# A change to a kernel

A Trainium2 kernel in Tile for eight cores. Each change is traced through the code before it is run; then its result is given, and at the end why.

## The inputs

From the reference program:

~~~python
D_MODEL = 1024
BATCH = 1
SEQ = 2048
DEPTH = 1
D_DN = 512
DN_HEADS = 4
DN_HEAD_DIM = 128
CONV_WIDTH = 4
CHUNK = 64
D_ATT = 512
ATT_HEADS = 8
ATT_HEAD_DIM = 64
DILATED_PATTERNS = ((128, 1), (512, 4), (2048, 16))
N_BUCKETS = 32
MAX_DISTANCE = 2048
D_MIX = D_DN + D_ATT
D_IN = 4 * D_DN + 2 * DN_HEADS + 4 * D_ATT
EPS = 1e-6
kernel_name = "hybrid_deltanet_dilated_attention_layer"
_drawn_inputs = setup_float32
def setup_float32(seed: int = 0) -> dict:
    key = jax.random.key(0)
    ks = jax.random.split(key, 11)
    x = jax.random.normal(ks[0], (BATCH, SEQ, D_MODEL), jnp.float32)
    norm_w = 1.0 + 0.1 * jax.random.normal(ks[1], (DEPTH, D_MODEL), jnp.float32)
    w_in = jax.random.normal(ks[2], (DEPTH, D_MODEL, D_IN), jnp.float32) * (D_MODEL ** -0.5)
    conv_w = jax.random.normal(ks[3], (DEPTH, CONV_WIDTH, 3 * D_DN), jnp.float32) * (CONV_WIDTH ** -0.5)
    a_log = jnp.log(jax.random.uniform(ks[4], (DEPTH, DN_HEADS), jnp.float32, minval=1.0, maxval=16.0))
    dt = jnp.exp(jax.random.uniform(ks[5], (DEPTH, DN_HEADS), jnp.float32,
                                    minval=math.log(1e-3), maxval=math.log(1e-1)))
    dt_bias = dt + jnp.log(-jnp.expm1(-dt))
    dn_norm_w = 1.0 + 0.1 * jax.random.normal(ks[6], (DEPTH, DN_HEAD_DIM), jnp.float32)
    q_norm_w = 1.0 + 0.1 * jax.random.normal(ks[7], (DEPTH, ATT_HEAD_DIM), jnp.float32)
    k_norm_w = 1.0 + 0.1 * jax.random.normal(ks[8], (DEPTH, ATT_HEAD_DIM), jnp.float32)
    rel_bias = 0.5 * jax.random.normal(ks[9], (ATT_HEADS, N_BUCKETS), jnp.float32)
    w_out = jax.random.normal(ks[10], (DEPTH, D_MIX, D_MODEL), jnp.float32) * (D_MIX ** -0.5)
    return {"x": x, "norm_w": norm_w, "w_in": w_in, "conv_w": conv_w, "a_log": a_log,
            "dt_bias": dt_bias, "dn_norm_w": dn_norm_w, "q_norm_w": q_norm_w,
            "k_norm_w": k_norm_w, "rel_bias": rel_bias, "w_out": w_out}
def setup_float32(seed=0):
    import zlib
    import numpy as np
    out = dict(_drawn_inputs(seed))
    spreads = {}
    factors = {'q_norm_w': 8.0, 'k_norm_w': 8.0}
    for name, (base, spread) in spreads.items():
        noise = np.random.default_rng([zlib.crc32(name.encode()), seed]).standard_normal(out[name].shape)
        drawn = base * np.exp(spread * noise) if base else spread * noise
        out[name] = __import__('jax').numpy.asarray(drawn.astype(out[name].dtype))
    for name, factor in factors.items():
        out[name] = (out[name] * factor).astype(out[name].dtype)
    return out
def setup_inputs():
    return {k: jnp.asarray(v).astype(jnp.bfloat16) for k, v in setup_float32(0).items()}
~~~

## The kernel

This version passes the check below.

~~~python
import math
import numpy as np
import ml_dtypes
from concourse import mybir
import concourse.bass as bass
from concourse.kernels.custom_comms.mesh import (
    tile_mesh_allgather_device,
    tile_mesh_alltoall_device,
)
from concourse.replica_groups import get_cc_xor_peer_info
BF = mybir.dt.bfloat16
F32 = mybir.dt.float32
A = mybir.AluOpType
AF = mybir.ActivationFunctionType
AX = mybir.AxisListType
ET = mybir.EngineType
G8 = [list(range(8))]
NEG = -1.0e30
DBG = False
def input_shard_spec():
    return {}
def _t5_bucket(dist):
    max_exact = 16
    d = np.maximum(dist, 1).astype(np.float64)
    large = max_exact + (np.log(d / max_exact) / math.log(2048 / max_exact) * 16).astype(np.int32)
    large = np.minimum(large, 31)
    return np.where(dist < max_exact, dist, large).astype(np.int32)
def _consts():
    i = np.arange(128)
    I, J = i[:, None], i[None, :]
    parts = {}
    parts["ident"] = (I == J) * 1.0
    parts["nident"] = (I == J) * -1.0
    parts["flip"] = (I + J == 127) * 1.0
    parts["tri"] = (I <= J) * 1.0
    parts["gt"] = (I > J) * 1.0
    parts["ones"] = np.ones((128, 128))
    parts["mnat"] = np.where(J >= I, NEG, 0.0)
    parts["mtr"] = np.where(J < I, -NEG, 0.0)
    parts["blk16"] = (I // 16 == J // 16) * 1.0
    parts["blk64"] = (I // 64 == J // 64) * 1.0
    parts["ipack"] = (I % 16 == np.arange(16)[None, :]) * 1.0
    for b in (16, 32, 64):
        c = np.arange(64)[None, :]
        parts[f"lm{b}"] = (((I // b) % 2 == 0) & (I // (2 * b) == c // b)) * 1.0
    u = np.arange(144)[None, :]
    parts["sel3"] = (u == 16 * (I % 8) + 15) * 1.0
    u = np.arange(132)[None, :]
    parts["sel2"] = (u == 4 * (I % 32) + 3) * 1.0
    parts["m3"] = (I // 8 == np.arange(16)[None, :]) * 1.0
    parts["m2"] = (I // 32 == np.arange(4)[None, :]) * 1.0
    row = (I % 64 < 24) * 1.0
    parts["gsel"] = np.where(I < 64, 1.0, -1.0) * row * (I % 8 == np.arange(8)[None, :])
    parts["rowp"] = np.where(I >= 64, 1.0, 0.0) * row * np.ones((1, 128))
    parts["pm12"] = -1.0 * ((I % 64) // 8 >= np.arange(1, 3)[None, :])
    parts["nid"] = -1.0 * (I == np.arange(16)[None, :])
    offs, cols, o = {}, [], 0
    for k, v in parts.items():
        offs[k] = (o, v.shape[1])
        cols.append(v)
        o += v.shape[1]
    big = np.concatenate(cols, 1).astype(ml_dtypes.bfloat16)
    t = np.arange(384)
    oh = np.zeros((33, 6, 384))
    for p, r in enumerate((1, 4, 16)):
        step = t - 127
        ok = (step >= 0) & (step <= 128)
        bk = _t5_bucket(np.clip(step, 0, 128) * r)
        f = np.zeros((33, 384))
        for x in range(384):
            if ok[x]:
                f[bk[x], x] = 1.0
            else:
                f[32, x] = NEG
        oh[:, p] = f
        rv = np.zeros((33, 384))
        rv[:, :383] = f[:, 382::-1]
        rv[32, 383] = NEG
        oh[:, 3 + p] = rv
    oh = oh.reshape(33, 6 * 384).astype(ml_dtypes.bfloat16)
    flag = np.ones((8, 4), np.float32)
    flag[0] = 0.0
    odd = np.repeat((np.arange(8) % 2).astype(np.float32)[:, None], 128, 1)
    return big, offs, oh, flag, odd
def kernel(tc, ins, outs):
    nc = tc.nc
    V, S_, T_, P_ = nc.vector, nc.scalar, nc.tensor, nc.gpsimd
    big, offs, oh_np, flag_np, odd_np = _consts()
    big_d = nc.inline_tensor(big, name="cbig")
    oh_d = nc.inline_tensor(oh_np, name="conehot")
    flag_d = nc.inline_tensor(flag_np, name="cflag")
    odd_d = nc.inline_tensor(odd_np, name="codd")
    bias_d = nc.dram_tensor("bias_skew", [1, 6 * 384], BF)
    x_in, w_in = ins["x"][0], ins["w_in"][0]
    conv_w, w_out = ins["conv_w"][0], ins["w_out"][0]
    norm_w, dn_w = ins["norm_w"][0], ins["dn_norm_w"][0]
    qn_w, kn_w = ins["q_norm_w"][0], ins["k_norm_w"][0]
    from contextlib import ExitStack
    with ExitStack() as es:
        pool = es.enter_context(tc.sbuf_pool(name="main", bufs=1))
        pp = es.enter_context(tc.psum_pool(name="ps", bufs=2))
        es1 = es.enter_context(ExitStack())
        s1 = es1.enter_context(tc.sbuf_pool(name="s1", bufs=1))
        wk = es1.enter_context(tc.sbuf_pool(name="wk1", bufs=2))
        esb = es.enter_context(ExitStack())
        s1b = esb.enter_context(tc.sbuf_pool(name="s1b", bufs=1, side="right"))
        wkb = esb.enter_context(tc.sbuf_pool(name="wk1b", bufs=2, side="right"))
        def pa(shape, dt=F32):
            return pp.tile(shape, dt, tag="a", bufs=4, name="pa")
        def pd(shape, dt=F32):
            return pp.tile(shape, dt, tag="d", bufs=4, name="pd")
        dbg_n = [0]
        def dbg(name, ap):
            if not DBG:
                return
            sh = list(ap.shape)
            d = nc.dram_tensor("dbg_" + name, sh, ap.dtype)
            nc.sync.dma_start(out=d[tuple(slice(None) for _ in sh)], in_=ap)
        pid = nc.sync.partition_id()
        pidv = nc.vector.partition_id()
        x_sb = s1.tile([128, 2, 1024], BF, name="x_sb")
        xr = pool.tile([128, 2, 1024], BF, name="xr")
        x_h = s1.tile([4, 1024], BF, name="x_h")
        flag = pool.tile([128, 1], F32, name="flag")
        V.memset(flag[:], 0.0)
        crow = s1.tile([128, 128], BF, name="crow")
        V.memset(crow[:], 0.0)
        relb = pool.tile([33, 1], BF, name="relb")
        V.memset(relb[:], 1.0)
        odd = pool.tile([128, 1], F32, name="odd")
        NW, DNW, QNW, KNW = 48, 56, 57, 58
        nc.sync.dma_start(out=x_sb[:], in_=x_in[bass.ds(pid * 256, 256), :].rearrange("(t p) d -> p t d", p=128))
        cb = pool.tile([128, big.shape[1]], BF, name="cb")
        S_.dma_start(out=cb[:, 0:128], in_=big_d[:, 0:128])
        S_.dma_start(out=cb[:, 128:], in_=big_d[:, 128:])
        nc.sync.dma_start(out=x_h[:], in_=x_in[bass.ds(((pid + 7) & 7) * 256 + 252, 4), :])
        nc.sync.dma_start(out=crow[0:48, :], in_=conv_w.rearrange("t (c p) -> (t c) p", p=128))
        S_.dma_start(out=crow[NW:NW + 8, :], in_=norm_w.rearrange("(c p) -> c p", p=128))
        S_.dma_start(out=crow[DNW:DNW + 1, :], in_=dn_w.unsqueeze(0))
        nc.sync.dma_start(out=flag[0:4], in_=flag_d[bass.ds(pid, 1), :].rearrange("o c -> c o"))
        nc.sync.dma_start(out=relb[0:32], in_=ins["rel_bias"][bass.ds(pid, 1), :].rearrange("o c -> c o"))
        nc.sync.dma_start(out=odd[:], in_=odd_d[bass.ds(pid, 1), :].rearrange("o c -> c o"))
        def C(k):
            o, n = offs[k]
            return cb[:, o:o + n]
        alog = pool.tile([128, 8], BF, name="alog")
        for j in range(2):
            P_.dma_start(out=crow[QNW:QNW + 1, 64 * j:64 * j + 64], in_=qn_w.unsqueeze(0))
            P_.dma_start(out=crow[KNW:KNW + 1, 64 * j:64 * j + 64], in_=kn_w.unsqueeze(0))
        P_.dma_start(out=alog[:, 0:4], in_=ins["a_log"][0].partition_broadcast(128))
        P_.dma_start(out=alog[:, 4:8], in_=ins["dt_bias"][0].partition_broadcast(128))
        oh = s1b.tile([33, 6 * 384], BF, name="oh")
        wr = w_in.rearrange("(k p) c -> p k c", p=128)
        w_ba = s1.tile([128, 8, 8], BF, name="w_ba")
        W = {}
        for nm, c0 in (("q", 0), ("k", 512), ("v", 1024), ("z", 1536), ("ga", 3592), ("av", 3080), ("aq", 2056), ("ak", 2568)):
            W[nm] = (s1b if nm[0] in "agz" else s1).tile([128, 8, 512], BF, name="w_" + nm)
            if nm[0] == "a":
                continue
            nc.sync.dma_start(out=W[nm][:], in_=wr[:, :, c0:c0 + 512])
            if nm == "v":
                nc.sync.dma_start(out=oh[:], in_=oh_d[:, :])
            if nm == "q":
                nc.sync.dma_start(out=w_ba[:], in_=wr[:, :, 2048:2056])
        kc = pool.tile([128, 8], F32, name="kc")
        V.memset(kc[:, 0:1], 1e-6)
        V.memset(kc[:, 2:3], math.log(0.125))
        V.memset(kc[:, 3:4], 1.0)
        V.memset(kc[:, 4:5], 0.0)
        EPS, ONE, ZERO = kc[:, 0:1], kc[:, 3:4], kc[:, 4:5]
        ss = pool.tile([128, 3], F32, name="ss")
        V.memset(ss[:], 1.0)
        hT = s1b.tile([128, 8, 260], BF, name="hT")
        cols = pool.tile([128, 64], F32, name="cols")
        dg = s1.tile([128, 48, 128], BF, name="dg")
        sendA = s1.tile([128, 8, 528], BF, name="sendA")
        recvA = pool.tile([128, 8, 528], BF, name="recvA")
        sendV = s1.tile([128, 8, 256], BF, name="sendV")
        recvV = pool.tile([128, 8, 256], BF, name="recvV")
        sendZ = s1b.tile([128, 8, 256], BF, name="sendZ")
        recvZ = pool.tile([128, 8, 256], BF, name="recvZ")
        sendB = s1b.tile([128, 8, 256], BF, name="sendB")
        recvB = pool.tile([128, 8, 256], BF, name="recvB")
        sendQ = s1b.tile([64, 8, 256], BF, name="sendQ")
        sendK = s1b.tile([64, 8, 256], BF, name="sendK")
        Qa = pool.tile([128, 2048], BF, name="Qa")
        Ka = pool.tile([128, 2048], BF, name="Ka")
        idn = C("ident")
        rhsF = [pool.tile([128, 8, 128], BF, name=f"rhsF{k}") for k in range(2)]
        for k in range(2):
            P_.tensor_copy(rhsF[k][0:64], C("gsel")[0:64].unsqueeze(2).to_broadcast([64, 8, 128]))
        LT = pool.tile([128, 3, 128], BF, name="LT")
        for k in range(2):
            P_.tensor_copy(LT[64:128, k], C("rowp")[64:128])
        P_.tensor_scalar(LT[:, 2], C("rowp"), -1.0, None, A.mult)
        pm12 = pool.tile([128, 2], F32, name="pm12")
        P_.tensor_copy(pm12[:], C("pm12"))
        with tc.manual_schedule(engines={ET.Activation}):
            S_.preload_act_table_set("natural_log_exp_and_others")
            j0 = s1.tile([128, 1024], BF, name="j0")
            for t in range(2):
                S_.activation(j0[:], x_sb[:, t], AF.Square, accum_out=ss[:, t:t + 1])
            j3 = s1.tile([4, 1024], BF, name="j3")
            V.tensor_tensor(j3[:], x_h[:], x_h[:], A.mult)
            V.reduce_sum(ss[0:4, 2:3], j3[:], axis=AX.X)
            rs = pool.tile([128, 3], F32, name="rs")
            S_.activation(rs[:], ss[:], AF.Ln, bias=EPS, scale=1.0 / 1024)
            S_.activation(rs[:], rs[:], AF.Exp, scale=-0.5)
            pc = pd([128, 128], BF)
            T_.transpose(pc[:], crow[:], idn)
            V.tensor_copy(cols[:], pc[:, 0:64])
            xs = s1.tile([128, 2, 1024], BF, name="xs")
            xhs = s1.tile([4, 1024], BF, name="xhs")
            with tc.high_priority():
                V.tensor_tensor(rs[0:4, 2:3], rs[0:4, 2:3], flag[0:4], A.mult)
                for t in range(2):
                    V.tensor_scalar(xs[:, t], x_sb[:, t], rs[:, t:t + 1], None, A.mult)
                V.tensor_scalar(xhs[:], x_h[:], rs[0:4, 2:3], None, A.mult)
                for g in range(4):
                    ph = (pd if g % 2 else pa)([128, 2, 260], BF)
                    for j in range(2):
                        ct = slice((2 * g + j) * 128, (2 * g + j) * 128 + 128)
                        for t in range(2):
                            T_.transpose(ph[:, j, 4 + 128 * t:132 + 128 * t], xs[:, t, ct], idn)
                        T_.transpose(ph[:, j, 0:4], xhs[:, ct], idn[0:4, 0:4])
                    for j in range(2):
                        kt = 2 * g + j
                        sc = cols[:, NW + kt:NW + kt + 1]
                        if g % 2:
                            S_.activation(hT[:, kt], ph[:, j], AF.Copy, scale=sc)
                        else:
                            V.tensor_scalar(hT[:, kt], ph[:, j], sc, None, A.mult)
            ea = pool.tile([128, 4], F32, name="ea")
            S_.activation(ea[:], alog[:, 0:4], AF.Exp)
            for c in range(12):
                for tap in range(4):
                    i = 12 * tap + c
                    e = (0, 1, 2, 1)[tap]
                    if e == 0:
                        S_.activation(dg[:, i], idn, AF.Copy, scale=cols[:, i:i + 1])
                    else:
                        (V if e == 1 else P_).tensor_scalar(dg[:, i], idn, cols[:, i:i + 1], None, A.mult)
            P_.memset(Ka[64:128], 0.0)
            P_.memset(Ka[64:80], 1.0)
            P_.memset(Qa[64:128], 0.0)
            pb = pd([128, 2, 8])
            for t in range(2):
                for kt in range(8):
                    T_.matmul(pb[:, t], hT[:, kt, 4 + 128 * t:132 + 128 * t], w_ba[:, kt], start=kt == 0, stop=kt == 7)
            arg = pool.tile([128, 2, 8], F32, name="arg")
            V.tensor_scalar(arg[:, :, 0:4], pb[:, :, 0:4], -1.0, None, A.mult)
            V.tensor_tensor(arg[:, :, 4:8], pb[:, :, 4:8], alog[:, 4:8].unsqueeze(1).to_broadcast([128, 2, 4]), A.add)
            ab = pool.tile([128, 2, 8], F32, name="ab")
            S_.activation(ab[:], arg[:], AF.Abs)
            S_.activation(ab[:], ab[:], AF.Exp, scale=-1.0)
            S_.activation(ab[:], ab[:], AF.Ln, bias=ONE)
            sp = pool.tile([128, 2, 8], F32, name="sp")
            V.scalar_tensor_tensor(sp[:], arg[:], 0.0, ab[:], A.max, A.add)
            gb = pool.tile([128, 4, 2, 4], F32, name="gb")
            V.tensor_scalar(gb[:, 0], sp[:, :, 0:4], -1.0, None, A.mult)
            V.scalar_tensor_tensor(gb[:, 1], sp[:, :, 4:8], -1.0, ea[:].unsqueeze(1).to_broadcast([128, 2, 4]), A.mult, A.mult)
            def proj(w, c, n0, out):
                for kt in range(8):
                    T_.matmul(out, w[:, kt, c * 128:c * 128 + 128], hT[:, kt, 1 + n0:260], start=kt == 0, stop=kt == 7)
            def conv_pair(w, pr, base):
                u = wk.tile([128, 2, 259], BF, name="u")
                for j in range(2):
                    pj = pa([128, 259])
                    proj(w, 2 * pr + j, 0, pj[:])
                    if j:
                        S_.activation(u[:, j], pj[:], AF.Copy)
                    else:
                        V.tensor_copy(u[:, j], pj[:])
                c = pd([128, 2, 256])
                for j in range(2):
                    for i in range(4):
                        T_.matmul(c[:, j], dg[:, 12 * i + base + 2 * pr + j], u[:, j, i:i + 256], start=i == 0, stop=i == 3)
                return c
            def dup(t, pr, off):
                d = t[:, 4 * pr:4 * pr + 4, off:off + 256].rearrange("p (j u) f -> p u j f", u=2)
                return d[:, 0], d[:, 1]
            pss = pd([128, 2, 2, 4])
            for a, nm in enumerate(("q", "k")):
                for pr in range(2):
                    c = conv_pair(W[nm], pr, 4 * a)
                    d0, d1 = dup(sendA, pr, 256 * a)
                    S_.activation(d0, c[:], AF.Silu)
                    P_.tensor_copy(d1, d0)
                    sq = wk.tile([128, 2, 256], BF, name="sq")
                    V.tensor_tensor(sq[:], d0, d0, A.mult)
                    for j in range(2):
                        for t in range(2):
                            T_.matmul(pss[:, a, t, 2 * pr + j:2 * pr + j + 1], sq[:, j, 128 * t:128 * t + 128], C("ones")[:, 0:1], start=True, stop=True)
            S_.preload_act_table_set("natural_log_exp_and_others")
            lnr = pool.tile([128, 2, 8], F32, name="lnr")
            S_.activation(lnr[:], pss[:].rearrange("p a t h -> p a (t h)"), AF.Ln, bias=EPS)
            for a in range(2):
                V.tensor_scalar(gb[:, 2 + a].rearrange("p t h -> p (t h)"), lnr[:, a], -0.5, -0.5 * math.log(128.0) if a == 0 else 0.0, A.mult, A.add)
            hl = pool.tile([128, 4, 2, 2, 4], BF, name="hl")
            V.tensor_copy(hl[:, :, 0], gb[:])
            V.tensor_tensor(hl[:, :, 1], gb[:], hl[:, :, 0], A.subtract)
            payv = sendA[:, :, 512:528].rearrange("p (h u) (t v) -> p u v t h", u=2, t=2)
            for u in range(2):
                V.tensor_copy(payv[:, u], hl[:].rearrange("p a b t h -> p (a b) t h"))
            tile_mesh_alltoall_device(tc, recvA[:], sendA[:], replica_groups=G8)
            for pr in range(2):
                c = conv_pair(W["v"], pr, 8)
                d0, d1 = dup(sendV, pr, 0)
                S_.activation(d0, c[:], AF.Silu)
                P_.tensor_copy(d1, d0)
                if pr == 0:
                    S_.dma_start(out=W["aq"][:], in_=wr[:, :, 2056:2568])
            tile_mesh_alltoall_device(tc, recvV[:], sendV[:], replica_groups=G8)
        es1.close()
        es2 = es.enter_context(ExitStack())
        pool0 = pool
        pool = es2.enter_context(tc.sbuf_pool(name="s2", bufs=1, reuse_waits="tile"))
        ident, flip, tri, gt, ones = C("ident"), C("flip"), C("tri"), C("gt"), C("ones")
        def bc1(ap, n):
            return ap.unsqueeze(1).to_broadcast([128, n, ap.shape[-1]])
        def bc2(ap, n):
            return ap.unsqueeze(2).to_broadcast([128, ap.shape[1], n])
        def mm(*a, **k):
            T_.matmul(*a, **k)
        Yd = pool0.tile([128, 8, 128], BF, name="Yd")
        Ydr = pool0.tile([128, 8, 128], BF, name="Ydr")
        Ya = [pool0.tile([64, 8, 128], BF, name=f"Ya{x}") for x in range(2)]
        bias = pool0.tile([128, 6, 256], BF, name="bias")
        bT, bN = bias[:, 0:3], bias[:, 3:6]
        half = (pidv & 1) * 4
        st = {}
        clk = [0.0]
        later = []
        def defer(ns, fn):
            later.append((clk[0] + ns, fn))
        def tick(ns):
            clk[0] += ns
            while True:
                due = [e for e in later if e[0] <= clk[0]]
                if not due:
                    return
                later.remove(due[0])
                due[0][1]()
        def halves(t, pr, lo):
            v = t[lo:lo + 64, 4 * pr:4 * pr + 4, :].rearrange("p (j u) f -> p u j f", u=2)
            return v[:, 0], v[:, 1]
        def proj_g(w, c, out):
            for kt in range(8):
                mm(out, w[:, kt, c * 128:c * 128 + 128], hT[:, kt, 4:260], start=kt == 0, stop=kt == 7)
                if kt % 2:
                    yield 262
        def g_z():
            for t in range(2):
                pj = pa([128, 4, 128])
                for kt in range(8):
                    mm(pj[:], hT[:, kt, 4 + 128 * t:132 + 128 * t], W["z"][:, kt], start=kt == 0, stop=kt == 7)
                    yield 213
                d = sendZ[:, :, 128 * t:128 * t + 128].rearrange("p (h u) f -> p u h f", u=2)
                S_.activation(d[:, 0], pj[:], AF.Silu)
                P_.tensor_copy(d[:, 1], d[:, 0])
            tile_mesh_alltoall_device(tc, recvZ[:], sendZ[:], replica_groups=G8)
        def g_ga():
            S_.dma_start(out=W["ak"][:], in_=wr[:, :, 2568:3080])
            S_.dma_start(out=W["av"][:], in_=wr[:, :, 3080:3592])
            for pr in range(2):
                pj = pa([128, 2, 256])
                for j in range(2):
                    yield from proj_g(W["ga"], 2 * pr + j, pj[:, j])
                for u, d in enumerate(halves(sendB, pr, 64)):
                    S_.activation(d, pj[64 * u:64 * u + 64], AF.Silu)
            S_.preload_act_table_set("natural_log_exp_and_others")
            st["nle"] = True
        def g_bias():
            brow = s1b.tile([1, 6 * 384], BF, name="brow")
            for k in range(0, 6 * 384, 512):
                w = min(512, 6 * 384 - k)
                pbk = pa([1, 512])
                mm(pbk[:, 0:w], relb[:], oh[:, k:k + w], start=True, stop=True)
                S_.activation(brow[:, k:k + w], pbk[:, 0:w], AF.Copy)
                yield 213
            nc.sync.dma_start(out=bias_d[:, :], in_=brow[:])
            nc.sync.dma_start(out=bias[:], in_=bass.AP(tensor=bias_d, offset=0, ap=[[1, 128], [384, 6], [1, 256]]))
        def g_qk(nm, sd, dst, col, a):
            def norm(pr, pj, sq):
                pn = pa([128, 2, 256])
                mm(pn[:], C("blk64"), sq[:], start=True, stop=True)
                ri = wkb.tile([128, 2, 256], F32, name="ri")
                S_.activation(ri[:], pn[:], AF.Ln, bias=EPS, scale=1.0 / 64)
                S_.activation(ri[:], ri[:], AF.Exp, scale=-0.5, bias=kc[:, 2:3] if a == 0 else ZERO)
                def scale():
                    for u, d in enumerate(halves(sd, pr, 0)):
                        p = slice(64 * u, 64 * u + 64)
                        V.scalar_tensor_tensor(d, pj[p], cols[p, col:col + 1], ri[p], A.mult, A.mult)
                    if pr:
                        tile_mesh_alltoall_device(tc, dst[0:64].rearrange("p (r f) -> p r f", r=8), sd[:], replica_groups=G8)
                defer(1500, scale)
            for pr in range(2):
                pj = pa([128, 2, 256])
                for j in range(2):
                    yield from proj_g(W[nm], 2 * pr + j, pj[:, j])
                sq = wkb.tile([128, 2, 256], BF, name="sq")
                S_.activation(sq[:], pj[:], AF.Square)
                defer(900, lambda pr=pr, pj=pj, sq=sq: norm(pr, pj, sq))
        def g_av():
            for pr in range(2):
                pj = pa([128, 2, 256])
                for j in range(2):
                    yield from proj_g(W["av"], 2 * pr + j, pj[:, j])
                for u, d in enumerate(halves(sendB, pr, 0)):
                    if u:
                        V.tensor_copy(d, pj[64 * u:64 * u + 64])
                    else:
                        S_.activation(d, pj[64 * u:64 * u + 64], AF.Copy)
            tile_mesh_alltoall_device(tc, recvB[:], sendB[:], replica_groups=G8)
            tick(1e6)
            esb.close()
        def tl(name, shape, dt=BF):
            return pool.tile(shape, dt, name=name)
        big3 = [128, 8, 128]
        alt = [0]
        def pq(shape, dt=F32):
            alt[0] ^= 1
            return (pd if alt[0] and "dn" in st else pa)(shape, dt)
        def dn():
            gl = pool.tile([128, 8, 8], BF, name="gl")
            V.tensor_copy(gl[:].rearrange("p v (r t) -> p v r t", t=2),
                          recvA[:, bass.ds(half, 4), 512:528].rearrange("p r (t v) -> p v r t", v=8))
            qk = pool.tile([128, 4, 512], BF, name="qk")
            V.tensor_copy(qk[:], recvA[:, bass.ds(half, 4), 0:512])
            def qTn(n):
                return qk[:, n // 2, (n % 2) * 128:(n % 2) * 128 + 128]
            def kTn(n):
                return qk[:, n // 2, 256 + (n % 2) * 128:256 + (n % 2) * 128 + 128]
            LBH, LBL, GH, GL_, LQH, LQL, LKH, LKL = range(8)
            grep = pool.tile([128, 8, 16, 8], BF, name="grep")
            V.tensor_copy(grep[:], gl[:].unsqueeze(2).to_broadcast([128, 8, 16, 8]))
            yield 700
            gr = [grep[:, v].rearrange("p a b -> p (a b)") for v in range(8)]
            pG = pd([128, 3, 128])
            idpm = cb[:, 0:256].rearrange("p (a b) -> p a b", a=2)
            T_.matmul(pG[:], gr[GH], bc1(tri, 3), start=True, stop=False)
            T_.matmul(pG[:], gr[GL_], bc1(tri, 3), start=False, stop=False)
            T_.matmul(pG[:, 0:2], gr[LKH], idpm, start=False, stop=False)
            T_.matmul(pG[:, 0:2], gr[LKL], idpm, start=False, stop=False)
            T_.matmul(pG[:, 0], gr[LBH], ident, start=False, stop=False)
            T_.matmul(pG[:, 0], gr[LBL], ident, start=False, stop=False)
            T_.matmul(pG[:, 2], gr[LQH], ident, start=False, stop=False)
            T_.matmul(pG[:, 2], gr[LQL], ident, start=False, stop=True)
            pg = pd([128, 4, 8])
            for k, terms in enumerate((
                    ((tri, GH), (tri, GL_), (ident, LBH), (ident, LBL), (ident, LKH), (ident, LKL)),
                    ((gt, GH), (gt, GL_), (ident, LKH), (ident, LKL)),
                    ((ones, GH), (ones, GL_)),
                    ((ident, LBH), (ident, LBL)))):
                for i, (m, v) in enumerate(terms):
                    T_.matmul(pg[:, k], m, gl[:, v], start=i == 0, stop=i == len(terms) - 1)
            h1 = pool.tile([128, 3, 128], BF, name="h1")
            V.tensor_copy(h1[:], pG[:])
            G2 = pool.tile([128, 3, 128], F32, name="G2")
            V.scalar_tensor_tensor(G2[:], h1[:], pm12[:, 0:1], pG[:], A.mult, A.add)
            h2 = pool.tile([128, 3, 128], BF, name="h2")
            V.tensor_copy(h2[:], G2[:])
            V.scalar_tensor_tensor(LT[0:64, 0:2], h2[0:64, 0:2], pm12[0:64, 1:2], G2[0:64, 0:2], A.mult, A.add)
            gp = pool.tile([128, 2, 128], BF, name="gp")
            V.scalar_tensor_tensor(gp[64:128], h2[64:128, 1:3], pm12[64:128, 1:2], G2[64:128, 1:3], A.mult, A.add)
            for k in range(2):
                V.tensor_tensor(rhsF[k][64:128], gp[64:128, k].unsqueeze(1).to_broadcast([64, 8, 128]),
                                C("gsel")[64:128].unsqueeze(2).to_broadcast([64, 8, 128]), A.mult)
            yield 3800
            st.update(kTn=kTn, qTn=qTn, qk=qk)
            while "nle" not in st:
                yield 1000
            eg = tl("eg", [128, 4, 8], F32)
            S_.activation(eg[:], pg[:], AF.Exp)
            beg, tail, glast, beta = (eg[:, k] for k in range(4))
            nbeg = tl("nbeg", [128, 8], F32)
            V.tensor_scalar(nbeg[:], beg, -1.0, None, A.mult)
            st.update(beg=nbeg, tail=tail, beta=beta)
            D_n, An, Ad = tl("D_n", big3), tl("An", big3), tl("Ad", big3)
            HS = [slice(0, 4), slice(4, 8)]
            pes = []
            for h, sl in enumerate(HS):
                pk = pa([128, 4, 128])
                for n in range(4):
                    mm(pk[:, n], kTn(4 * h + n), kTn(4 * h + n), start=True, stop=True)
                pes.append(pk)
            for sl in HS:
                pe = pd([128, 4, 128])
                mm(pe[:], ident, bc1(C("mnat"), 4), start=True, stop=False)
                mm(pe[:], LT[:, 0], rhsF[0][:, sl], start=False, stop=True)
                S_.activation(D_n[:, sl], pe[:], AF.Exp)
            Up = tl("Up", [128, 8, 16])
            V.tensor_copy(Up[:], bc1(C("ipack"), 8))
            yield 1000
            for pk, sl in zip(pes, HS):
                V.tensor_tensor(An[:, sl], pk[:], D_n[:, sl], A.mult)
                V.tensor_tensor(Ad[:, sl], An[:, sl], bc1(C("blk16"), 4), A.mult)
            yield 1300
            for it in range(15):
                for h, sl in enumerate(HS):
                    pu = pd([128, 4, 16])
                    for n in range(4):
                        mm(pu[:, n], Ad[:, 4 * h + n], Up[:, 4 * h + n], start=True, stop=True)
                    V.tensor_tensor(Up[:, sl], bc1(C("ipack"), 4), pu[:], A.subtract)
                    yield 262
            while "dn2" not in st:
                yield 500
            attT, qd, Bm, ktl = (st[k] for k in ("attT", "qd", "Bm", "ktl"))
            U = tl("U", big3)
            for sl in HS:
                V.tensor_tensor(
                    U[:, sl].rearrange("p n (b c) -> p n b c", c=16),
                    C("blk16").rearrange("p (b c) -> p b c", c=16).unsqueeze(1).to_broadcast([128, 4, 8, 16]),
                    Up[:, sl].unsqueeze(2).to_broadcast([128, 4, 8, 16]), A.mult)
            yield 700
            Tx, Yt = tl("Tx", big3), tl("Yt", [128, 8, 64])
            for b in (16, 32, 64):
                Uos = []
                for h, sl in enumerate(HS):
                    Uo = U[:, sl].rearrange("p n (q two b) -> p n q two b", two=2, b=b)[:, :, :, 1, :]
                    Uos.append(Uo)
                    py = pd([128, 4, 64])
                    for n in range(4):
                        mm(py[:, n], An[:, 4 * h + n], Uo[:, n], start=True, stop=True)
                    V.tensor_tensor(Yt[:, sl], py[:], bc1(C(f"lm{b}"), 4), A.mult)
                    px = pd([128, 4, 128], BF)
                    for n in range(4):
                        T_.transpose(px[:, n], U[:, 4 * h + n], ident)
                    S_.activation(Tx[:, sl], px[:], AF.Copy)
                    yield 262
                for h, sl in enumerate(HS):
                    pz = pd([128, 4, 64])
                    for n in range(4):
                        mm(pz[:, n], Tx[:, 4 * h + n], Yt[:, 4 * h + n], start=True, stop=True)
                    V.tensor_tensor(Uos[h], Uos[h], pz[:].rearrange("p n (q b) -> p n q b", b=b), A.subtract)
                    yield 262
            X, MT, RT = tl("X", [128, 8, 256]), tl("MT", big3), tl("RT", big3)
            for n in range(0, 8, 2):
                px = pd([128, 2, 256])
                for j in range(2):
                    mm(px[:, j], U[:, n + j], Bm[:, n + j], start=True, stop=True)
                S_.activation(X[:, n:n + 2], px[:], AF.Copy)
                yield 262
            for h, sl in enumerate(HS):
                pm_ = pd([128, 4, 128])
                for n in range(4):
                    mm(pm_[:, n], X[:, 4 * h + n, 128:256], ktl[:, 4 * h + n], start=True, stop=True)
                S_.activation(MT[:, sl], pm_[:], AF.Copy)
                yield 262
            S32, Sb = tl("S32", [128, 9, 128], F32), tl("Sb", [128, 9, 128])
            def chain(steps, zero):
                for n in range(steps):
                    pst = pd([128, 128])
                    z = zero and n == 0
                    mm(pst[:], ktl[:, n], X[:, n, 0:128], start=True, stop=z)
                    if z:
                        V.tensor_copy(Sb[:, 1], pst[:])
                        V.tensor_copy(S32[:, 1], pst[:])
                        yield 400
                        continue
                    mm(pst[:], MT[:, n], Sb[:, n], start=False, stop=True)
                    if n + 1 < 8:
                        V.scalar_tensor_tensor(Sb[:, n + 1], S32[:, n], glast[:, n:n + 1], pst[:], A.mult, A.add)
                    if n + 1 < steps or zero:
                        V.scalar_tensor_tensor(S32[:, n + 1], S32[:, n], glast[:, n:n + 1], pst[:], A.mult, A.add)
                    yield 480
            yield from chain(8, True)
            sta = tl("sta", [128, 8, 128], F32)
            tile_mesh_allgather_device(tc, sta[:], S32[:, 8], "R p f -> S p R f", replica_groups=G8)
            for h, sl in enumerate(HS):
                pr_ = pd([128, 4, 128])
                mm(pr_[:], ident, qd[:, sl], start=True, stop=False)
                for n in range(4):
                    mm(pr_[:, n], X[:, 4 * h + n, 128:256], attT[:, 4 * h + n], start=False, stop=n == 3)
                S_.activation(RT[:, sl], pr_[:], AF.Copy)
            zs = tl("zs", [128, 4, 256])
            V.tensor_copy(zs[:], recvZ[:, bass.ds(half, 4), :])
            yield 3500
            prev = sta[:, bass.ds((pidv + 7) & 7, 1), :].rearrange("p o f -> p (o f)")
            V.tensor_scalar(Sb[:, 0], prev, odd[:], None, A.mult)
            V.tensor_scalar(S32[:, 0], prev, odd[:], None, A.mult)
            yield 400
            yield from chain(7, False)
            oz, osq, oss = tl("oz", big3), tl("osq", big3, F32), tl("oss", [128, 8], F32)
            for h, sl in enumerate(HS):
                po = pd([128, 4, 128])
                for j in range(4):
                    n = 4 * h + j
                    mm(po[:, j], attT[:, n], X[:, n, 0:128], start=True, stop=False)
                    mm(po[:, j], RT[:, n], Sb[:, n], start=False, stop=True)
                S_.activation(osq[:, sl], po[:], AF.Square)
                V.tensor_tensor(oz[:, sl], po[:], zs[:, 2 * h:2 * h + 2].rearrange("p r (t f) -> p (r t) f", t=2), A.mult)
                V.reduce_sum(oss[:, sl], osq[:, sl], axis=AX.X)
                yield 300
            ors = tl("ors", [128, 8], F32)
            S_.activation(ors[:], oss[:], AF.Ln, bias=EPS, scale=1.0 / 128)
            S_.activation(ors[:], ors[:], AF.Exp, scale=-0.5)
            yield 1200
            yp = tl("yp", big3)
            V.tensor_tensor(yp[:], oz[:], bc2(ors[:], 128), A.mult)
            yield 1000
            pyt = pd(big3, BF)
            for n in range(8):
                T_.transpose(pyt[:, n], yp[:, n], ident)
            S_.activation(Yd[:], pyt[:], AF.Copy, scale=cols[:, DNW:DNW + 1])
            tile_mesh_alltoall_device(tc, Ydr[:], Yd[:], replica_groups=G8)
            es2.close()
            st["dn"] = True
        def dn2():
            while "beg" not in st:
                yield 1e9
            kTn, qTn, qk, nbeg, tail, beta = (st[k] for k in ("kTn", "qTn", "qk", "beg", "tail", "beta"))
            attT, qd, D_t, egr = tl("attT", big3), tl("qd", big3), tl("D_t", big3), tl("egr", big3)
            Bm, ktl, kn = tl("Bm", [128, 8, 256]), tl("ktl", big3), tl("kn", big3)
            for h in range(2):
                sl = slice(4 * h, 4 * h + 4)
                pe = pa([128, 4, 128])
                mm(pe[:], ident, bc1(C("mtr"), 4), start=True, stop=False)
                mm(pe[:], LT[:, 1], rhsF[1][:, sl], start=False, stop=True)
                S_.activation(D_t[:, sl], pe[:], AF.Exp, scale=-1.0)
                yield 430
                pq = pa([128, 4, 128])
                for n in range(4):
                    mm(pq[:, n], kTn(4 * h + n), qTn(4 * h + n), start=True, stop=True)
                defer(500, lambda pq=pq, sl=sl: V.tensor_tensor(attT[:, sl], pq[:], D_t[:, sl], A.mult))
                yield 260
                pe = pa([128, 4, 128])
                mm(pe[:], LT[:, 2], rhsF[1][:, sl], start=True, stop=True)
                S_.activation(egr[:, sl], pe[:], AF.Exp)
                defer(700, lambda h=h, sl=sl: V.tensor_tensor(
                    qd[:, sl].rearrange("p (r t) c -> p r t c", t=2),
                    qk[:, 2 * h:2 * h + 2, 0:256].rearrange("p r (t c) -> p r t c", t=2),
                    egr[:, sl].rearrange("p (r t) c -> p r t c", t=2), A.mult))
                yield 213
            pkn = pa(big3, BF)
            for n in range(8):
                T_.transpose(pkn[:, n], kTn(n), ident)
            S_.activation(kn[:], pkn[:], AF.Copy)
            yield 530
            def scales():
                for n in range(8):
                    V.tensor_scalar(ktl[:, n], kn[:, n], tail[:, n:n + 1], None, A.mult)
                    V.tensor_scalar(Bm[:, n, 128:256], kn[:, n], nbeg[:, n:n + 1], None, A.mult)
                    yield 150
            vs = tl("vs", [128, 4, 256])
            V.tensor_copy(vs[:], recvV[:, bass.ds(half, 4), :])
            yield 600
            pvn = pa(big3, BF)
            for n in range(8):
                T_.transpose(pvn[:, n], vs[:, n // 2, (n % 2) * 128:(n % 2) * 128 + 128], ident)
            yield 530
            ks = scales()
            for n in range(8):
                S_.activation(Bm[:, n, 0:128], pvn[:, n], AF.Copy, scale=beta[:, n:n + 1])
                next(ks)
                yield 200
            tick(3000)
            st.update(attT=attT, qd=qd, Bm=Bm, ktl=ktl, dn2=True)
        def tok(ap, p, n):
            if p == 0:
                return ap[:, n * 128:n * 128 + 128]
            if p == 1:
                return ap[:, (n % 4) * 512 + n // 4:(n % 4) * 512 + n // 4 + 509:4]
            return ap[:, n:n + 2033:16]
        def tok2(ap, p, n):
            if p == 0:
                return ap[:, n * 128 - 128:n * 128 + 128]
            o = (n % 4) * 512 + n // 4 - 512
            return ap[:, o:o + 1021:4]
        def g_att():
            s3 = es.enter_context(tc.sbuf_pool(name="s3", bufs=1, side="right", reuse_waits="tile"))
            wk = es.enter_context(tc.sbuf_pool(name="wk3", bufs=2, side="right", reuse_waits="tile"))
            w_o = s3.tile([128, 8, 1024], BF, name="w_o")
            nc.sync.dma_start(out=xr[:, 0], in_=x_in[bass.ds(pid * 128, 128), :])
            nc.sync.dma_start(out=xr[:, 1], in_=x_in[bass.ds(pid * 128 + 1024, 128), :])
            nc.sync.dma_start(out=w_o[:], in_=w_out.rearrange("(t p) c -> p t c", p=128))
            va = []
            for p in range(3):
                v = s3.tile([128, 16, 128], BF, name=f"va{p}")
                P_.memset(v[:, :, 64:128], 1.0)
                va.append(v)
            mx = [s3.tile([128, 16], F32, name=f"mx{p}") for p in range(3)]
            for p in range(2):
                for g in range(8):
                    yield 475
                    pmx = pa([128, 2, 256])
                    T_.matmul(pmx[:], flip, bc1(bN[:, p], 2), start=True, stop=False)
                    first = []
                    for j in range(2):
                        n = 2 * g + j
                        if n % (16 if p == 0 else 4) == 0:
                            T_.matmul(pmx[:, j, 128:256], tok(Qa, p, n), tok(Ka, p, n), start=False, stop=j == 1)
                            first.append(j)
                        else:
                            T_.matmul(pmx[:, j], tok(Qa, p, n), tok2(Ka, p, n), start=False, stop=j == 1)
                    if first:
                        V.reduce_max(mx[p][:, 2 * g:2 * g + 1], pmx[:, 0:1, 128:256], axis=AX.X)
                        V.reduce_max(mx[p][:, 2 * g + 1:2 * g + 2], pmx[:, 1:2], axis=AX.X)
                    else:
                        V.reduce_max(mx[p][:, 2 * g:2 * g + 2], pmx[:], axis=AX.X)
            for g in range(4):
                yield 475
                pmx = pa([128, 4, 128])
                T_.matmul(pmx[:], flip, bc1(bN[:, 2, 128:256], 4), start=True, stop=False)
                for j in range(4):
                    T_.matmul(pmx[:, j], tok(Qa, 2, 4 * g + j), tok(Ka, 2, 4 * g + j), start=False, stop=j == 3)
                V.reduce_max(mx[2][:, 4 * g:4 * g + 4], pmx[:], axis=AX.X)
            rh3 = s3.tile([128, 16, 16], BF, name="rh3")
            V.tensor_tensor(rh3[:], bc2(mx[2][:], 16), bc1(C("m3"), 16), A.mult)
            rh2 = s3.tile([128, 4, 4, 4], BF, name="rh2")
            V.tensor_tensor(rh2[:], mx[1][:].rearrange("p (r b) -> p r b", r=4).unsqueeze(3).to_broadcast([128, 4, 4, 4]),
                            C("m2").unsqueeze(1).unsqueeze(1).to_broadcast([128, 4, 4, 4]), A.mult)
            mj = s3.tile([128, 16], F32, name="mj")
            mb = s3.tile([128, 16], BF, name="mb")
            def joint():
                pj = pa([128, 2, 16])
                for r in range(16):
                    mm(pj[:, 0], C("sel3")[:, 15 - r:143 - r], rh3[:, r], start=r == 0, stop=r == 15)
                for r in range(4):
                    mm(pj[:, 1], C("sel2")[:, 3 - r:131 - r], rh2[:, r].rearrange("p b c -> p (b c)"), start=r == 0, stop=r == 3)
                V.tensor_tensor(mj[:], mx[0][:], pj[:, 0], A.max)
                V.tensor_tensor(mb[:], mj[:], pj[:, 1], A.max)
                def rows():
                    for b in range(4):
                        pmt = pa([1, 4, 128])
                        for n in range(4):
                            mm(pmt[:, n], mb[:, 4 * b + n:4 * b + n + 1], ident, start=True, stop=True)
                        S_.activation(Qa[64:65, 512 * b:512 * b + 512], pmt[:].rearrange("p a t -> p (a t)"), AF.Copy, scale=-1.0)
                defer(1000, rows)
            defer(1000, joint)
            rB = recvB[:].rearrange("p r f -> p (r f)")
            for p in range(3):
                for h in range(2):
                    pv = pa([128, 8, 128], BF)
                    for n in range(8):
                        T_.transpose(pv[:, n], tok(rB, p, 8 * h + n), ident)
                    yield 530
                    S_.activation(va[p][:, 8 * h:8 * h + 8, 0:64], pv[:, :, 0:64], AF.Copy)
            def to_rank0(parts):
                groups = [(i, g) for i in range(len(parts)) for g in ((range(1, 4), range(4, 8)) if i == len(parts) - 1 else (range(1, 8),))]
                with tc.collective(replica_groups=G8, shared_outs=[p[2][:] for p in parts], sems=len(groups), alternate_barrier_sems=True) as cc:
                    for arm in tc.SwitchCoreId([ET.Pool, ET.SP]):
                        rank = arm.logical % 8
                        if rank:
                            peer = get_cc_xor_peer_info(arm.logical, rank, node_id_4=arm.node_id_4)
                            for k, (i, g) in enumerate(groups):
                                if rank in g:
                                    cc.remote_dma(parts[i][2][:, rank], parts[i][3][:], remote_sem=cc.sems[k], pid=peer.peer_pid,
                                                  routing_id=peer.peer_routing_id, dma_engine_mask=peer.peer_dma_mask)
                            continue
                        cc.wait_entry_barrier(synchronizes=[])
                        for k, (i, g) in enumerate(groups):
                            x, c, oa, ow = parts[i]
                            dst = outs[0][0, 1024 * x:1024 * x + 1024, 512 * c:512 * c + 512].rearrange("(r p) d -> p r d", p=128)
                            total = sum(
                                bin(get_cc_xor_peer_info(arm.logical + r, r, node_id_4=arm.node_id_4).peer_dma_mask).count("1")
                                for r in g)
                            if g[0] == 1:
                                nc.sync.dma_start(out=dst[:, 0], in_=ow[:])
                            cc.wait_inc(cc.sems[k], total, acquire=[oa[:, g[0]:g[-1] + 1]])
                            nc.sync.dma_start(out=dst[:, g[0]:g[-1] + 1], in_=oa[:, g[0]:g[-1] + 1])
            def out_proj(x):
                if "s4" not in st:
                    st["s4"] = es.enter_context(tc.sbuf_pool(name="s4", bufs=1, reuse_waits="tile"))
                Yr = Yrs[x]
                Yc = wk.tile([128, 4, 128], BF, name="Yc")
                for u in range(2):
                    V.tensor_copy(Yc[64 * u:64 * u + 64], Yr[:].rearrange("p (t u) f -> p u t f", u=2)[:, u])
                parts, pfs = [], []
                for c in range(2):
                    pf = pq([128, 512])
                    for t in range(4):
                        T_.matmul(pf[:], Ydr[:, 2 * t + x], w_o[:, t, 512 * c:512 * c + 512], start=t == 0, stop=False)
                    pfs.append(pf)
                for c in range(2):
                    oa = st["s4"].tile([128, 8, 512], BF, name=f"oa{x}{c}")
                    ow = st["s4"].tile([128, 512], BF, name=f"ow{x}{c}")
                    for t in range(4):
                        T_.matmul(pfs[c][:], Yc[:, t], w_o[:, 4 + t, 512 * c:512 * c + 512], start=False, stop=t == 3)
                    V.tensor_tensor(ow[:], pfs[c][:], xr[:, x, 512 * c:512 * c + 512], A.add)
                    parts.append((x, c, oa, ow))
                return parts
            Yrs = []
            pend = []
            def flush(depth=1):
                while len(pend) > depth:
                    pend.pop(0)()
            for b in range(4):
                pO = (pd if "dn" in st else pa)([128, 512])
                first = [True]
                def pv_mm(out, lhsT, rhs, last=False, pO=pO, first=first):
                    mm(out, lhsT, rhs, start=first[0], stop=last, skip_group_check=True)
                    first[0] = False
                for p in range(2):
                    for jj in range(2):
                        pS = pq([128, 2, 2, 128])
                        mm(pS[:].rearrange("p a c q -> p a (c q)"), flip, bc1(bT[:, p], 2), start=True, stop=False)
                        info = []
                        for j in range(2):
                            n = 4 * b + 2 * jj + j if p == 0 else 4 * (2 * jj + j) + b
                            prev = (n > 0) if p == 0 else (b > 0)
                            info.append((n, prev))
                            for c in ((0, 1) if prev else (0,)):
                                mm(pS[:, j, c], tok(Ka, p, n - c), tok(Qa, p, n), start=False, stop=j == 1 and c == int(prev))
                        pT = wk.tile([128, 2, 2, 128], BF, name="pT", bufs=4)
                        if all(pv for _, pv in info):
                            S_.activation(pT[:], pS[:], AF.Exp)
                        else:
                            S_.activation(pT[:, :, 0], pS[:, :, 0], AF.Exp)
                            if info[1][1]:
                                S_.activation(pT[:, 1, 1], pS[:, 1, 1], AF.Exp)
                        yield 480
                        flush()
                        def pv(info=info, p=p, jj=jj, pT=pT, pO=pO, pv_mm=pv_mm):
                            for j in range(2):
                                n, prev = info[j]
                                q = 2 * jj + j
                                o = pO[:, 128 * q:128 * q + 128] if p == 0 else pO[:, q:512:4]
                                for c in ((0, 1) if prev else (0,)):
                                    pv_mm(o, va[p][:, n - c], pT[:, j, c])
                        pend.append(pv)
                        yield 260
                pS = pq([128, 16, 32])
                mm(pS[:], flip, bT[:, 2, 32 * b:32 * b + 32].unsqueeze(1).to_broadcast([128, 16, 32]), start=True, stop=False)
                for r in range(16):
                    mm(pS[:, r], tok(Ka, 2, r), Qa[:, 512 * b + r:512 * b + r + 497:16], start=False, stop=r == 15)
                pT3 = wk.tile([128, 16, 32], BF, name="pT3")
                S_.activation(pT3[:], pS[:], AF.Exp)
                yield 700
                flush()
                def fin(b=b, pT3=pT3, pO=pO, pv_mm=pv_mm):
                    for r in range(16):
                        pv_mm(pO[:, r:512:16], va[2][:, r], pT3[:, r], last=r == 15)
                    li = wk.tile([128, 512], F32, name="li")
                    lg = wk.tile([64, 512], F32, name="lg")
                    parts = 2 if b % 2 else 1
                    w = 512 // parts
                    for k in range(parts):
                        c = slice(w * k, w * k + w)
                        S_.activation(li[64:128, c], pO[64:128, c], AF.Ln)
                        S_.activation(li[64:128, c], li[64:128, c], AF.Exp, scale=-1.0)
                        (V if b == 3 else P_).tensor_tensor(lg[:, c], li[64:128, c], recvB[64:128, 2 * b:2 * b + 2].rearrange("p a c -> p (a c)")[:, c], A.mult)
                        V.tensor_tensor(Ya[b // 2][:, 4 * (b % 2):4 * (b % 2) + 4].rearrange("p a c -> p (a c)")[:, c], pO[0:64, c], lg[:, c], A.mult)
                    if b % 2:
                        Yr = wk.tile([64, 8, 128], BF, name="Yr")
                        tile_mesh_alltoall_device(tc, Yr[:], Ya[b // 2][:], replica_groups=G8)
                        Yrs.append(Yr)
                pend.append(fin)
                yield 400
                if b == 2 and "dn" in st:
                    st["op0"] = out_proj(0)
                    to_rank0(st["op0"])
                    yield 3400
            flush(0)
            while "dn" not in st:
                yield 10000
            if "op0" not in st:
                st["op0"] = out_proj(0)
                to_rank0(st["op0"])
            to_rank0(out_proj(1))
        with tc.manual_schedule(engines={ET.Activation, ET.PE, ET.DVE, ET.Pool}):
            rest = [g_ga, dn2, g_bias, lambda: g_qk("aq", sendQ, Qa, QNW, 0), lambda: g_qk("ak", sendK, Ka, KNW, 1), g_av, g_att]
            cur = [None]
            def fill(ns):
                while ns > 0:
                    if cur[0] is None:
                        if not rest:
                            return False
                        cur[0] = rest.pop(0)()
                    try:
                        v = next(cur[0])
                        ns -= v
                        tick(min(v, 3000))
                    except StopIteration:
                        cur[0] = None
                return True
            for _ in g_z():
                pass
            for t in dn():
                fill(t)
            while fill(100000):
                pass
~~~

## The check

Each version is built for the chip and then run in the instruction-level simulator with its race detector on. The run must end, and the outputs must be finite and agree with the reference within bounds. A version can fail by a data race, a semaphore race, a deadlock, NaN or inf, wrong values, a read of memory that it has not written, or a refusal by the build. The simulator fills memory that was never written with NaN and refuses most reads of bytes that still belong to an earlier tile. Tile gives a tile its slot at its first write; tiles of one tag take their slots in the order in which the code first writes them, while other ready work may be reordered; a deadlock over slots is found when the kernel is built.

## Change 1, to the kernel above

~~~diff
--- before.py
+++ after.py
@@ -412,8 +412,10 @@
                     else:
                         S_.activation(d, pj[64 * u:64 * u + 64], AF.Copy)
             tile_mesh_alltoall_device(tc, recvB[:], sendB[:], replica_groups=G8)
+        def g_close():
             tick(1e6)
             esb.close()
+            yield 0
         def tl(name, shape, dt=BF):
             return pool.tile(shape, dt, name=name)
         big3 = [128, 8, 128]
@@ -859,7 +861,7 @@
                 to_rank0(st["op0"])
             to_rank0(out_proj(1))
         with tc.manual_schedule(engines={ET.Activation, ET.PE, ET.DVE, ET.Pool}):
-            rest = [g_ga, dn2, g_bias, lambda: g_qk("aq", sendQ, Qa, QNW, 0), lambda: g_qk("ak", sendK, Ka, KNW, 1), g_av, g_att]
+            rest = [g_ga, g_av, dn2, g_bias, lambda: g_qk("aq", sendQ, Qa, QNW, 0), lambda: g_qk("ak", sendK, Ka, KNW, 1), g_close, g_att]
             cur = [None]
             def fill(ns):
                 while ns > 0:
~~~

### Trace

1. Hunk 1 splits `g_av`: its `tick(1e6)` and `esb.close()` move to a new generator `g_close`, which ends with `yield 0`. This concerns the pools `s1b` and `wkb` (right side) and the `later` list. Hunk 2 changes `rest`: `g_av` now runs straight after `g_ga`, and `g_close` runs between `g_qk("ak")` and `g_att`. No shape, tag or semaphore line is edited.

2. Does the earlier `g_av` lack inputs? `W["av"]` is loaded by `S_.dma_start(out=W["av"][:], ...)` inside `g_ga`, which comes first. `hT` is complete. `sendB` rows 64:128 are written by `g_ga` through `halves(sendB, pr, 64)`, and rows 0:64 by `g_av`. The collective into `recvB` is emitted after both. Its readers, `rB` and the `lg` multiply, stay in `g_att`. This closes.

3. Does `AF.Copy` after the table preload of `g_ga` need another set? The Trainium skill states that copy is filler present in every activation set. Operands are PSUM to SBUF on ScalarE and VectorE, both legal. The `pa` tiles of `g_av` are consumed at once. Closed.

4. What does `esb.close()` depend on? To be safe here, all users of `s1b` and `wkb` should already be emitted, among them those of `sendK`, `W["ak"]`, `sq`, `ri`. Part of `g_qk` is deferred: `defer(900, ... norm(...))`, and `norm` itself ends with `defer(1500, scale)`. So the chain has two stages.

5. The old order, by the clock. `g_qk("ak")` ends just after deferring norm for pr=1, at time T. `g_av` then gives 2·2·4 = 16 yields of 262, or 4192 ns. Norm runs at the fourth yield (1048), and `scale` is due at 2548 and runs at the tenth (2620). Both stages are out before `tick(1e6)`, so the close is safe.

6. The new order, by the clock. For pr=0 of "ak", norm is deferred at T0 and runs at T0+1048; its scale is due at T0+2548. The projection of pr=1 spans 8·262 = 2096, so that scale is still queued when the generator ends at T = T0+2096. Norm for pr=1 is due at T+900. `StopIteration` sets `cur[0] = None` with no tick, and `g_close` starts.

7. `tick(1e6)`: `clk[0] += ns` first, giving T+1000000. Due entries are scale of pr=0 and norm of pr=1, and both run. Norm executes `defer(1500, scale)`, which appends T+1000000+1500. The loop recomputes `due`: 1001500 is above 1000000, so the list is empty and `tick` returns. Scale for pr=1 is still pending when `esb.close()` runs. `yield 0` leads to `tick(0)`, which adds nothing.

8. What is in that pending scale? With `pr` equal to 1 it writes the second half of `sendK` from `pj`, `cols` and `ri`, and issues `tile_mesh_alltoall_device(tc, dst[0:64]..., sd[:])` with `dst` = `Ka`. That is the only write of `Ka` rows 0:64 in the kernel; `P_.memset(Ka[64:128], 0.0)` and the 1.0 memset cover only the upper rows.

9. `g_att` by hand. Its first step opens `s3` and `wk3` on the right side, over the freed space, and emits the `w_o` load and the `va` memsets. It yields 475 (clock +475), then emits g=0: `T_.matmul(pmx[:, j, 128:256], tok(Qa, p, n), tok(Ka, p, n), ...)`. Further yields bring +950 and +1425; only the fourth reaches +1900 and runs scale. So g=0, 1 and 2 read `Ka` over all 128 partitions ahead of its rows 0:64 being written in program order. Dependencies follow program order, so nothing makes these matmuls wait for the later collective.

10. Does `Qa` share this? The scale of "aq" pr=1 falls due 900+1500 after its end, inside the 4192 ns of "ak". It is emitted in time; only `Ka` is affected.

11. Further damage: scale also touches `sendK` and `ri` after their pools closed, with `s3` tiles claiming that space. It also keeps `pj` in one of four "a" slots while three `pmx` tiles are requested. Whether the builder turns either into a slot cycle or a refusal is not settled by the printed lines.

12. Weighing: on every schedule the first three `pmx` groups precede the only write of `Ka[0:64]`, and the last scale uses released tiles. The expected first failure is a read of unwritten or reassigned memory. A build-time deadlock over the late accessors is the main alternative.

Verdict before the run: it reads memory that it has not written, or goes out of bounds (chance of passing: 3 in 100).

### Result

The version deadlocked.

~~~text
concourse.bass_interp.DeadlockException: Deadlock detected!
Core 0, ins I-1301, BassTilePoolBoundary (release boundary of pool wk1b) from kernel.py::417 deadlocked waiting for instruction I-1349, InstTensorScalarPtr from kernel.py::393 to complete in instruction I-1301
Core 0, ins I-1301, BassTilePoolBoundary (release boundary of pool wk1b) from kernel.py::417 deadlocked waiting for instruction I-1350, InstTensorScalarPtr from kernel.py::393 to complete in instruction I-1301
Core 0, ins I-1301, BassTilePoolBoundary (release boundary of pool wk1b) from kernel.py::417 deadlocked waiting for instruction I-5310, BassTileRelease from test.py::544 to start in instruction I-1301
Core 0, ins I-1302, BassTilePoolBoundary (release boundary of pool s1b) from kernel.py::417 deadlocked waiting for instruction I-1355, InstRemoteDMABroadcastHostgenTriggerAnt from custom_comms/mesh.py::144 to complete in instruction I-1302
Core 0, ins I-1302, BassTilePoolBoundary (release boundary of pool s1b) from kernel.py::417 deadlocked waiting for instruction I-5129, BassTileRelease from test.py::544 to start in instruction I-1302
Core 0, ins I-1303, BassTilePoolBoundary (alloc boundary of pool s3) from kernel.py::673 deadlocked waiting for instruction I-1302, BassTilePoolBoundary (release boundary of pool s1b) from kernel.py::417 to start in instru
~~~

## Trying a fix

Steps 7 and 11 found it. I-1349 and I-1350, from line 393, are the pr=1 `scale` multiplies; I-1355 is likely its `Ka` exchange. All follow boundaries I-1301 and I-1302, which wait for them. The last line is cut. `g_close` must drain both deferred stages before `esb.close()`.

~~~diff
--- before.py
+++ after.py
@@ -414,5 +414,6 @@
             tile_mesh_alltoall_device(tc, recvB[:], sendB[:], replica_groups=G8)
         def g_close():
-            tick(1e6)
+            while later:
+                tick(1e6)
             esb.close()
             yield 0
~~~

The first `tick` emits the pr=0 `scale` and the pr=1 `norm`; the second emits the pr=1 `scale` with its exchange, and `later` is empty. The close and the reads of `Ka` in `g_att` then follow. The loop ends because `scale` defers nothing. At most two `pj` tiles and one `pn` need the four "a" slots. What remains is a fault of the moved `g_av` among the `dn` work, where one `pj` beside two `pk` tiles still fits. Chance of passing: 88 in 100.

The patched version passed the check.

The run confirms that the build gets past the boundaries and that `g_av` may stand ahead of `dn2`; the patched version was not run on a chip. The patch cures the fault and keeps both moves. It gives up only room to put other work between the last `norm` and its `scale`. No other place shows the slip: the defers of `dn2` have one stage, which its own yields cover, and the two stages of `joint` and `rows` in `g_att` are covered by the six yields of 530 that follow.

## Why change 1 failed

A pool's release boundary waits for every accessor of its tiles, and a pool opened over that space waits for the boundary. DVE is under `manual_schedule`, so it keeps emitted order. In `g_att` the `V.reduce_max` writes into `mx[0]`, a tile of `s3`, are emitted ahead of the late `scale`. They likely close the cycle. Before the change, the 4192 ns of `g_av` carried both stages out ahead of the close.

On a chip. The build stops while the instructions are being ordered, so no program exists and nothing reaches a chip.

The trace in hindsight. Steps 4 to 9 reached the mechanism, but step 12 ranked its effects wrongly. Step 11 called a slot cycle "not settled by the printed lines". The rules of the check say that a deadlock over slots is found when the kernel is built, before any simulated read, and the ordered queues of DVE and Pool with `s3` on the freed side pointed to one. Step 12's "the last scale uses released tiles" is false: both boundaries were still waiting, so neither pool had been released and `s3` had no space. Step 11's "with `s3` tiles claiming that space" is false for the same reason. Step 10's due time is slightly off: the norm of "aq" runs at 1048, so its scale is due at 2548, not 2400; its conclusion holds.

Step 9's finding, matmuls ahead of the only write of `Ka[0:64]`, is a second fault by program order. It did not get to run, as the build stopped first. The patched version does not have it, since the scale is emitted before `g_att`. The counts of steps 5 and 9 hold.

To carry over. When a pool's close is moved nearer to deferred work, count the stages of the defer chain against the ticks before the close: one large `tick` here runs only entries already due, and not one that they queue. The release boundary also waits for an accessor emitted after it. Where that accessor is itself held behind an instruction that needs the freed space, as on an engine that keeps emitted order, forecast a build-time deadlock before any bad read.
